# A change to a kernel

A Trainium2 kernel in raw Bass. Each change is traced through the code before it is run; then its result is given, and at the end why.

## The inputs

From the reference program:

~~~python
D_MODEL = 1024
BATCH = 1
SEQ = 256
DEPTH = 2
HEAD_DIM = D_MODEL // 8
DILATED_CONFIGS = ((128, 1), (512, 4), (2048, 16))
N_GROUPS = len(DILATED_CONFIGS)
N_SLOT_HEADS = 4
N_ATTN_HEADS = N_GROUPS * N_SLOT_HEADS
QKV_WIDTH = 3 * N_ATTN_HEADS * HEAD_DIM
ATTN_WIDTH = N_SLOT_HEADS * HEAD_DIM
N_MEM = 256
N_MEM_HEADS = 4
MEM_WIDTH = N_MEM_HEADS * HEAD_DIM
N_FOURIER_GROUPS = 4
FOURIER_GROUP_DIM = HEAD_DIM
FOURIER_WIDTH = N_FOURIER_GROUPS * FOURIER_GROUP_DIM
MIX_WIDTH = ATTN_WIDTH + MEM_WIDTH
D_FF = ((8 * D_MODEL // 3 + 255) // 256) * 256
N_EXPERTS = 8
TOP_K = 2
D_FF_EXPERT = 7 * D_MODEL // 2
ALPHA = (2.0 * DEPTH) ** 0.25
BETA = (8.0 * DEPTH) ** -0.25
LN_EPS = 1e-5
NEG_INF = -1e30
N_EVEN = (DEPTH + 1) // 2
N_ODD = DEPTH // 2
kernel_name = "hybrid_dilated_fourier_memory_moe_encoder"
~~~

The reference program's inputs, by name, type and shape:

~~~text
x: float32 [1, 256, 1024]
mem: float32 [1, 256, 1024]
a_w_in: float32 [1, 1024, 5120]
a_w_mem_kv: float32 [1, 1024, 1024]
a_w_out: float32 [1, 1024, 1024]
a_ln1_g: float32 [1, 1024]
a_ln1_b: float32 [1, 1024]
a_ffn_gate: float32 [1, 1024, 2816]
a_ffn_up: float32 [1, 1024, 2816]
a_ffn_down: float32 [1, 2816, 1024]
a_ln2_g: float32 [1, 1024]
a_ln2_b: float32 [1, 1024]
b_w_in: float32 [1, 1024, 1024]
b_fourier_g: float32 [1, 4, 128]
b_w_mem_kv: float32 [1, 1024, 1024]
b_w_out: float32 [1, 1024, 1024]
b_ln1_g: float32 [1, 1024]
b_ln1_b: float32 [1, 1024]
b_router_w: float32 [1, 1024, 8]
b_router_b: float32 [1, 8]
b_moe_gate: float32 [1, 8, 1024, 3584]
b_moe_up: float32 [1, 8, 1024, 3584]
b_moe_down: float32 [1, 8, 3584, 1024]
b_ln2_g: float32 [1, 1024]
b_ln2_b: float32 [1, 1024]
~~~

## The kernel

This version passes the check below. Parts that the changes do not touch are left out, as marked.

~~~python
import concourse.bass as bass
from concourse import mybir
from contextlib import ExitStack
def hybrid_encoder(nc, t):
    f32, f32r, i32 = mybir.dt.float32, mybir.dt.float32r, mybir.dt.int32
    ALU, ACT, AX = mybir.AluOpType, mybir.ActivationFunctionType, mybir.AxisListType
    P = 128
    _, S, D = t["x"].shape
    TT = S // P
    KC = D // P
    NM = t["mem"].shape[1]
    HD = D // 8
    NS = 4
    NG = 3
    AW = NS * HD
    FF = t["a_ffn_gate"].shape[2]
    NE, FE = t["b_moe_gate"].shape[1], t["b_moe_gate"].shape[3]
    PW = 512
    UNIT = 2048
    SCALE = float(HD) ** -0.5
    DEPTH = 2
    ALPHA = (2.0 * DEPTH) ** 0.25
    EPS = 1e-5
    NH = NG * NS
    assert (P, TT, KC, NM, AW) == (128, 2, 8, S, PW)
    PANEL = KC * PW // UNIT
    PROJ = t["a_w_in"].shape[2] // PW
    U_MEM_A = 0
    U_MEM_B = U_MEM_A + 2 * PANEL
    U_IN_A = U_MEM_B + 2 * PANEL
    U_OUT_A = U_IN_A + PROJ * PANEL
    U_FFN = U_OUT_A + 2 * PANEL
    FULL = FF // PW
    REST = FF - FULL * PW
    assert KC * REST == UNIT
    U_FFN_DOWN = U_FFN + FULL * 2 * PANEL + 2
    FCH = FF // P
    U_IN_B = U_FFN_DOWN + FCH // 2
    U_OUT_B = U_IN_B + 2 * PANEL
    U_MOE = U_OUT_B + 2 * PANEL
    STEPS = FE // PW
    STEP_U = 6
    EXP_U = STEPS * STEP_U
    PASS_U = NE * EXP_U
    R = 6
    RD = 3
    CAP = P
    ctx = ExitStack()
    with ctx:
        base = (nc.sbuf_base + 31) // 32 * 32
        SLOT = UNIT * 4
        def at(name, shape, dt, off):
            return nc.alloc_sbuf_tensor_at(name, shape, dt, offset=base + off)
        RAW = at("RAW", [P, R, UNIT], f32, 0)
        HI = at("HI", [P, R, UNIT], f32r, R * SLOT)
        EXT = (R + RD) * SLOT
        EXT2 = EXT + RD * SLOT
        LOD = at("LOD", [P, RD, UNIT], f32r, EXT2)
        LOE = at("LOE", [P, RD, UNIT], f32r, EXT2 + RD * SLOT)
        REST0 = EXT2 + 2 * RD * SLOT
        EXTB = EXT2 + RD * SLOT
        QKT = at("QKT", [P, 2 * NH, S], f32, EXT)
        V = at("V", [P, TT, NG * AW], f32, EXTB)
        TAIL = EXTB + TT * NG * AW * 4
        STG = at("STG", [P, 2, TT, PW], f32, TAIL)
        PT = at("PT", [P, 8, P], f32, TAIL)
        MASK = at("MASK", [P, TT, PW], f32, TAIL + 8192)
        HTH = at("HTH", [P, FCH, S], f32r, EXT)
        HTL = at("HTL", [P, FCH, S], f32r, EXTB)
        UF = at("UF", [P, TT, PW], f32, EXT)
        DFTP = at("DFTP", [P, TT, 2 * S], f32, EXT + 4096)
        DFTC = at("DFTC", [P, 2, P], f32, EXT + 8192)
        FA = at("FA", [P, NS, 2 * S], f32, EXT + 9216)
        FG = at("FG", [P, AW], f32, EXT + 17408)
        STGB = at("STGB", [P, TT, PW], f32, EXTB + 2 * SLOT)
        PTB = at("PTB", [P, 4, P], f32, EXTB + 2 * SLOT + 4096)
        X = at("X", [P, TT, D], f32, REST0)
        XTH = at("XTH", [P, KC, S], f32r, REST0 + 8192)
        XTL = at("XTL", [P, KC, S], f32r, REST0 + 16384)
        MIXH = at("MIXH", [P, KC, S], f32r, REST0 + 8192)
        MIXL = at("MIXL", [P, KC, S], f32r, REST0 + 16384)
        M0 = REST0 + 24576
        MEMX = at("MEMX", [P, TT, D], f32, RD * 0 + EXT)
        MTH = at("MTH", [P, KC, S], f32r, M0)
        MTL = at("MTL", [P, KC, S], f32r, M0 + 8192)
        PR = at("PR", [P, 2, TT, PW], f32, M0)
        LNG = at("LNG", [P, D], f32, M0)
        LNB = at("LNB", [P, D], f32, M0 + 4096)
        SIG = at("SIG", [P, TT, PW], f32, M0 + 8192)
        HB = at("HB", [P, TT, PW], f32, M0 + 12288)
        M1 = M0 + 16384
        QMT = at("QMT", [P, NS, S], f32, M1)
        KMT = [at("KMT0", [P, NS, S], f32, M1 + 4096), at("KMT1", [P, NS, S], f32, M1 + 8192)]
        VM = [at("VM0", [P, TT, PW], f32, M1 + 12288), at("VM1", [P, TT, PW], f32, M1 + 16384)]
        C0 = M1 + 20480
        IDN = at("IDN", [P, P], f32, C0)
        SM = at("SM", [P, 152], f32, C0 + 512)
        C1 = C0 + 512 + 608
        XG = at("XG", [P, TT, D], f32, REST0 + 8192)
        XEH = at("XEH", [P, KC, CAP], f32r, M0)
        XEL = at("XEL", [P, KC, CAP], f32r, M0 + 4096)
        ESIG = at("ESIG", [P, PW], f32, M0 + 8192)
        EH = at("EH", [P, PW], f32, M0 + 10240)
        EHTH = at("EHTH", [P, PW // P, CAP], f32r, M0 + 12288)
        EHTL = at("EHTL", [P, PW // P, CAP], f32r, M0 + 14336)
        YH = at("YH", [P, D], f32r, M1)
        YL = at("YL", [P, D], f32r, M1 + 4096)
        Y = at("Y", [P, D], f32, M1)
        CURS = at("CURS", [P, TT, CAP], f32r, M1 + 8192)
        CURT = at("CURT", [P, TT, P], f32r, M1 + 9216)
        IOT = at("IOT", [P, P], f32, C1)
        TRI = at("TRI", [P, 2 * P], f32, C1 + 512)
        RTH = at("RTH", [P, KC, S], f32r, REST0 + 16384)
        RTL = at("RTL", [P, KC, S], f32r, M0 + 8192)
        RW = at("RW", [P, KC, NE], f32, C1 + 1536)
        RWP = at("RWP", [P, KC, P], f32r, M1 + 4096)
        LT = at("LT", [2 * NE, S], f32, M1 + 8192)
        RB = at("RB", [P, NE], f32, C1 + 1792)
        RC = at("RC", [P, TT, NE, NE], f32, M1 + 1024)
        RC2 = at("RC2", [P, TT, NE, NE], f32, M1 + 1536)
        RC3 = at("RC3", [P, TT, NE, NE], f32, M1 + 2048)
        LOWM = at("LOWM", [P, NE, NE], f32, C1 + 1824)
        RS = at("RS", [P, 8, TT, NE], f32, M1 + 2816)
        POSC = at("POSC", [P, TT, 2, NE + 1], f32, M1 + 11776)
        CURC = at("CURC", [P, TT, 2], f32, M1 + 11936)
        CNT = at("CNT", [1, 8], f32, M1 + 11968)
        NP_ = at("NP_", [1, 8], i32, M1 + 12000)
        CG = at("CG", [P, 1], f32, M1 + 12064)
        EARLY = [at("EARLY0", [P, UNIT], f32, M1 + 12288), at("EARLY1", [P, UNIT], f32, REST0 + 16384)]
        LNG4 = at("LNG4", [P, D], f32, REST0 + 16384)
        LNB4 = at("LNB4", [P, D], f32, REST0 + 20480)
        MX, NMX, SUM, RSUM = SM[:, 0:2], SM[:, 2:4], SM[:, 4:6], SM[:, 6:8]
        MXB, NMXB, SUMB, RSUMB = SM[:, 8:10], SM[:, 10:12], SM[:, 12:14], SM[:, 14:16]
        BN = SM[:, 16:64].rearrange("p (t s) -> p t s", t=2)
        MV = SM[:, 64:68].rearrange("p (t s) -> p t s", t=2)
        VE, RSTD = SM[:, 68:70], SM[:, 70:72]
        FBN = SM[:, 72:120].rearrange("p (g s) -> p g s", g=8)
        FMV = SM[:, 120:136].rearrange("p (g s) -> p g s", g=8)
        FVE, FRS = SM[:, 136:144], SM[:, 144:152]
        PS = ctx.enter_context(nc.psum_tensor("PS", [P, 8, PW], f32))
        def sem(name):
            return ctx.enter_context(nc.semaphore(name))
        raw_in = [sem(f"raw_in{i}") for i in range(R)]
        early_in = [sem("early_in0"), sem("early_in1")]
        hi_done = sem("hi_done")
        lo_done = sem("lo_done")
        used = sem("used")
# ... lines 148 to 167 left out
        gat_done, xeh_done, xel_done = sem("gat_done"), sem("xeh_done"), sem("xel_done")
# ... lines 169 to 175 left out
        def rows(w, k0, k1, c0, cn):
            return w[k0 * P:k1 * P, bass.ds(c0, cn)].rearrange("(c p) n -> p c n", p=P)
        def panel_units(w, c0):
            return [rows(w, 4 * h, 4 * h + 4, c0, PW) for h in range(PANEL)]
        def out_units(w):
            return [rows(w, 4 * h, 4 * h + 4, n * PW, PW) for h in range(2) for n in range(2)]
# ... lines 182 to 197 left out
        assert len(dense_units) == U_MOE
        def expert_unit(kind, e, p, h):
            if kind == "down":
                w = t["b_moe_down"][0, e, bass.ds(p * PW + h * 2 * P, 2 * P), :]
                return w.rearrange("(c p) n -> p c n", p=P)
            w = t["b_moe_gate" if kind == "gate" else "b_moe_up"]
            return w[0, e, 4 * h * P:(4 * h + 4) * P, bass.ds(p * PW, PW)].rearrange("(c p) n -> p c n", p=P)
        GATE_UP = [("gate", 0), ("gate", 1), ("up", 0), ("up", 1)]
        DOWN = [("down", 0), ("down", 1)]
        def slot_of(o):
            return (U_MOE + o) % R, (U_MOE + o) // R + 1
        EARLY_U = EXP_U - 2
        EARLY_E = 1
        def split_slot(o):
            return (o + RD) % R
        def lo_slot(s):
            return LOD[:, s] if s < RD else LOE[:, s - RD]
        F_MEM, F_X = 0, 4
        F_K = 8
        F_X1 = F_K + 2 * 9
        F_H = F_X1 + 4
        F_X2 = F_H + 2 * (FULL + 1)
        F_QB = F_X2 + 4
        F_X3 = F_QB + 2
        TH = {F_MEM: 0, F_X: 4, F_X1: 8, F_H: 12, F_X2: 12 + 2 * (FULL + 1), F_X3: 16 + 2 * (FULL + 1)}
        def fbank(f):
            return PS[:, 4 + f % 4]
        def fill_view(f, dst):
            c, w = dst.shape[1], dst.shape[2]
            return fbank(f)[:, 0:c * w].rearrange("p (c w) -> p c w", w=w)
        KPAN = {0: (0, KMT[0]), 2: (1, KMT[1])}
# ... lines 229 to 231 left out
        PAN_OUT_A, PAN_B, PAN_OUT_B = 14, 14, 16
        JOBS = [("slot", h, h) for h in range(NS)] + [("mem0", h, NS + h) for h in range(NS)]
        JOBS += [("mem1", h, NS + h) for h in range(NS)]
        JOBS_A, JOBS_B = range(0, 2 * NS), range(2 * NS, 3 * NS)
        def width(j):
            return PW if JOBS[j][0] == "slot" else S
        def blocks(j):
            out = [(tt, kt * P) for kt in range(TT) for tt in range(TT)]
            if JOBS[j][0] == "slot":
                out += [(tt, grp * P) for grp in (2, 3) for tt in range(TT)]
            return out
        def score_bank(j, tt):
            if j in JOBS_A:
                return PS[:, 2 * (j % 2) + tt, 0:width(j)]
            return PS[:, 4 + j % 2, tt * S:(tt + 1) * S]
        def scores_of(j):
            if j in JOBS_A:
                return PS[:, 2 * (j % 2):2 * (j % 2) + 2, 0:width(j)]
            return PS[:, 4 + j % 2].rearrange("p (t s) -> p t s", t=TT)
        def prob_blocks(j):
            if j in JOBS_A:
                return PS[:, 4:6].rearrange("p b n -> p (b n)")[:, 0:len(blocks(j)) * P]
            return PS[:, 6]
        def prob_sbuf(j):
            return (PT if j in JOBS_A else PTB)[:, 0:len(blocks(j)), :].rearrange("p b n -> p (b n)")
        O_FOURIER = 2 * NS
        def o_index(j):
            return j if j < O_FOURIER else j + NS
        def out_bank(i):
            if i < O_FOURIER:
                return PS[:, 6 + i % 2, 0:S]
            if i < O_FOURIER + NS:
                return PS[:, i - O_FOURIER, 0:S]
            return PS[:, 7, 0:S]
        def half_bank(half, tt):
            return half * 2 + tt
        @block.sync
        def _(sp):
            sp.dma_start(IDN[:, :], t["c_ident"]).then_inc(idn_in, 16)
            for u, src in enumerate(dense_units):
                if u == 1:
# ... lines 273 to 275 left out
                elif u == 2:
                    sp.dma_start(X[:, :, :], t["x"][0].rearrange("(p t) d -> p t d", t=TT)).then_inc(x_in, 16)
                if u >= R:
                    sp.wait_ge(lo_done, u - R + 1)
                c = src.shape[1]
                sp.dma_start(RAW[:, u % R].rearrange("p (c n) -> p c n", c=c), src).then_inc(raw_in[u % R], 16)
            def load(ub, kind, e, p, h, o):
                sp.wait_ge(lo_done, ub + (o - R + 1))
                s, _turn = slot_of(o)
                c = 2 if kind == "down" else 4
                sp.dma_start(RAW[:, s].rearrange("p (c n) -> p c n", c=c),
                             expert_unit(kind, e, p, h)).then_inc(raw_in[s], 16)
            def early(h):
                src = expert_unit("down", EARLY_E, STEPS - 1, h)
                sp.dma_start(EARLY[h][:, :].rearrange("p (c n) -> p c n", c=2), src).then_inc(early_in[h], 16)
            def expert(q, e):
                ub = q * PASS_U + e * EXP_U + U_MOE
                for i, (kind, h) in enumerate(GATE_UP):
                    load(ub, kind, e, 0, h, i)
                def panel(p, prev, up, early_buffers=False):
                    for i, (kind, h) in enumerate(GATE_UP):
                        load(up, kind, e, p, h, 4 + i)
                    load(up, "down", e, prev, 0, 8)
                    if early_buffers:
                        sp.wait_ge(o_done, 4 * NS)
                        early(0)
                    load(up, "down", e, prev, 1, 9)
                    if early_buffers:
                        sp.wait_ge(lg_done, 1)
                        early(1)
                first = 1
                if q == 0 and isinstance(e, int) and e == 0:
                    panel(1, 0, ub, True)
                    first = 2
                with sp.Fori(first, STEPS) as p:
                    panel(p, p - 1, ub + (p - 1) * STEP_U)
                if not (q == 0 and isinstance(e, int) and e == EARLY_E):
                    for i, (kind, h) in enumerate(DOWN):
                        load(ub, kind, e, STEPS - 1, h, EARLY_U + i)
            expert(0, 0)
            expert(0, EARLY_E)
            with sp.Fori(EARLY_E + 1, NE) as e:
                expert(0, e)
            sp.wait_ge(route_done, 1)
            n_pass = sp.value_load(NP_[0:1, 0:1], min_val=1, max_val=2)
            with sp.If(n_pass > 1):
                with sp.Fori(0, NE) as e:
                    expert(1, e)
            sp.wait_ge(lo_done, U_MOE + (EARLY_E + 1) * EXP_U)
            sp.dma_start(LNG4[:, :], t["b_ln2_g"][0].partition_broadcast(P)).then_inc(ln4_in, 16)
            sp.dma_start(LNB4[:, :], t["b_ln2_b"][0].partition_broadcast(P)).then_inc(ln4_in, 16)
            for tt in range(TT):
                sp.wait_ge(x_done, 6 + tt + 1)
                sp.dma_start(t["out"][0].rearrange("(p t) d -> p t d", t=TT)[:, tt, :], X[:, tt, :]).then_inc(out_done, 16)
            sp.wait_ge(out_done, 16 * TT)
        @block.gpsimd
        def _(gp):
            gp.wait_ge(used, 4)
            gp.dma_start(MASK[:, :, :], t["c_mask"]).then_inc(mask_in, 16)
            norms = [("a_ln1_g", "a_ln1_b", ol_done, 2 * NS),
# ... lines 336 to 354 left out
        def _(act):
            def hi(u):
                act.wait_ge(raw_in[u % R], 16 * (u // R + 1))
                if u >= RD:
                    act.wait_ge(used, u - RD + 1)
                nc.scalar.activation(HI[:, u % RD], RAW[:, u % R], ACT.Copy).then_inc(hi_done, 1)
            def hi_fill(f, dst):
                act.wait_ge(tp_done, f + 1)
                nc.scalar.activation(dst, fill_view(f, dst), ACT.Copy).then_inc(th_done, 1)
            def hi_fills(f0, dst, js=range(2 * TT)):
                for j in js:
                    tt, k = divmod(j, 2)
                    hi_fill(f0 + j, dst[:, 4 * k:4 * k + 4, tt * P:(tt + 1) * P])
            def panel_out(n, dst, lo_bank):
                u = 2 * n if n < PAN_B else U_IN_B + 2 * (n - PAN_B)
                act.wait_ge(used, u + PANEL)
                if n in KPAN and KPAN[n][0] >= 2:
                    act.wait_ge(tp_done, F_K + 2 * (KPAN[n][0] - 1))
                nc.scalar.activation(dst, PS[:, lo_bank:lo_bank + 2], ACT.Copy).then_inc(pan_free, 1)
            def exps(j):
                act.wait_ge(mx_done, j + 1)
                b, w = j % 2, width(j)
                nmx, total = (NMX, SUM) if b == 0 else (NMXB, SUMB)
                for tt in range(TT):
                    nc.scalar.activation(PR[:, b, tt, 0:w], PR[:, b, tt, 0:w], ACT.Exp, bias=nmx[:, tt:tt + 1],
                                         scale=SCALE, accum_out=total[:, tt:tt + 1]).then_inc(ex_done, 1)
            def probs_t(j):
                act.wait_ge(ptp_done, j + 1)
                if j > 0:
                    act.wait_ge(o_done, o_index(j - 1) + 1)
                nc.scalar.activation(prob_sbuf(j), prob_blocks(j), ACT.Copy).then_inc(pt_done, 1)
            def job_hi(j):
                mix_hi(o_index(j), JOBS[j][2])
            def mix_hi(i, chunk):
                act.wait_ge(o_done, i + 1)
                nc.scalar.activation(MIXH[:, chunk, :], out_bank(i), ACT.Copy).then_inc(oh_done, 1)
            def deviation(k, tt):
                act.wait_ge(var_done, TT * k + tt + 1)
                nc.scalar.activation(RSTD[:, tt:tt + 1], VE[:, tt:tt + 1], ACT.Sqrt).then_inc(sd_done, 1)
            def hi_first(o):
                s, turn = slot_of(o)
                act.wait_ge(raw_in[s], turn * 16)
                nc.scalar.activation(HI[:, split_slot(o)], RAW[:, s], ACT.Copy).then_inc(hi_done, 1)
# ... lines 398 to 430 left out
            def sigmoids(p, w):
                act.wait_ge(used, U_FFN + 4 * p + (2 if p < FULL else 1))
                if p > 0:
                    act.wait_ge(h_done, p)
                for tt in range(TT):
                    nc.scalar.activation(SIG[:, tt, 0:w], PS[:, tt, 0:w], ACT.Sigmoid).then_inc(sig_done, 1)
            def hidden_hi(p, c):
                for tt in range(TT):
                    hi_fill(F_H + 2 * p + tt, HTH[:, 4 * p:4 * p + c, tt * P:(tt + 1) * P])
# ... lines 440 to 490 left out
            deviation(2, 0)
            act.wait_ge(used, U_MOE)
            hi_fills(F_X3, RTH, range(0, 2))
            deviation(2, 1)
# ... lines 495 to 500 left out
            nc.scalar.activation(X[:, :, :], XG[:, :, :], ACT.Copy, scale=ALPHA).then_inc(xs_done, 1)
            def hi_expert(ub, turns, o, all_turns=False):
                s, turn = slot_of(o)
                if not all_turns and o % R >= EARLY_U % R:
                    turn -= 1
                act.wait_ge(raw_in[s], (turns + turn) * 16)
                act.wait_ge(used, ub + (o - R + 1))
                nc.scalar.activation(HI[:, split_slot(o)], RAW[:, s], ACT.Copy).then_inc(hi_done, 1)
            def hi_early(h):
                act.wait_ge(early_in[h], 16)
                act.wait_ge(used, U_MOE + EARLY_E * EXP_U + EARLY_U + (h - R + 1))
                nc.scalar.activation(HI[:, split_slot(EARLY_U + h)], EARLY[h][:, :], ACT.Copy).then_inc(hi_done, 1)
            def gathered_hi(gb):
                for k in range(2):
                    act.wait_ge(gat_done, gb + k + 1)
                    nc.scalar.activation(XEH[:, 4 * k:4 * k + 4, :].rearrange("p c s -> p (c s)"), PS[:, 5 + k],
                                         ACT.Copy).then_inc(xeh_done, 1)
            def y_hi():
                for half in range(2):
                    nc.scalar.activation(YH[:, half * PW:(half + 1) * PW], PS[:, 2 + half], ACT.Copy,
                                         scale=CG[:, 0:1]).then_inc(yh_done, 1)
            def expert(q, e, back=None, all_turns=False, early=False):
                ub = q * PASS_U + e * EXP_U + U_MOE
                te = q * (PASS_U // R) + e * (EXP_U // R)
                st = q * NE * STEPS + e * STEPS
                def sigmoid(u, step, o):
                    act.wait_ge(used, u + (o + 1))
                    nc.scalar.activation(ESIG[:, :], PS[:, 0], ACT.Sigmoid).then_inc(esig_done, 1)
                def hidden_hi_e(step):
                    act.wait_ge(et_done, step + 1)
                    nc.scalar.activation(EHTH[:, :, :].rearrange("p c s -> p (c s)"), PS[:, 4],
                                         ACT.Copy).then_inc(eth_done, 1)
                if back is not None:
                    hi_expert(ub, te, 0, all_turns)
                    hi_expert(ub, te, 1, all_turns)
                    act.wait_ge(used, ub)
                    y_hi()
                    hi_expert(ub, te, 2, all_turns)
                    hi_expert(ub, te, 3, all_turns)
                    hi_expert(ub, te, 4, all_turns)
                if back is None:
                    hi_expert(ub, te, 6, all_turns)
                sigmoid(ub, st, 1)
                for o in ((7, 8) if back is None else (5, 6, 7, 8)):
                    hi_expert(ub, te, o, all_turns)
                hidden_hi_e(st)
                sigmoid(ub, st + 1, 5)
                act.wait_ge(ct_done, q * NE + e + 1)
                nc.scalar.activation(CURT[:, :, :].rearrange("p t s -> p (t s)"), PS[:, 5, 0:2 * P],
                                     ACT.Copy).then_inc(ctt_done, 1)
                nc.scalar.activation(CG[:, :], PS[:, 5, 2 * P:2 * P + 1], ACT.Copy).then_inc(ctt_done, 1)
                hi_expert(ub, te, 9, all_turns)
                with act.Fori(2, STEPS) as p:
                    up, tp = ub + (p - 1) * STEP_U, te + (p - 1)
                    for o in (4, 5, 6, 7, 8):
                        hi_expert(up, tp, o, all_turns)
                    hidden_hi_e(st + p - 1)
                    sigmoid(up, st + p, 5)
                    hi_expert(up, tp, 9, all_turns)
                for h in range(2):
                    if early:
                        hi_early(h)
                    else:
                        hi_expert(ub, te, EARLY_U + h, all_turns)
                hidden_hi_e(st + STEPS - 1)
                gathered_hi(e * 2 + (q * 18 + 2))
            gathered_hi(0)
            expert(0, 0, all_turns=True)
            expert(0, EARLY_E, 0, all_turns=True, early=True)
            with act.Fori(EARLY_E, NE - 1) as b:
                expert(0, b + 1, b)
            act.wait_ge(route_done, 1)
            n_pass = act.value_load(NP_[0:1, 0:1], min_val=1, max_val=2)
            with act.If(n_pass > 1):
                gathered_hi(18)
                with act.Fori(0, NE) as e:
                    expert(1, e, e + (NE - 1))
            act.wait_ge(used, n_pass * PASS_U + U_MOE)
            act.wait_ge(ctt_done, n_pass * (2 * NE))
            for half in range(2):
                nc.scalar.activation(Y[:, half * PW:(half + 1) * PW], PS[:, 2 + half], ACT.Copy,
# ... lines 582 to 585 left out
        def _(dve):
            chain = [0]
            def link(ins):
                mark(ins)
                settle()
            def mark(ins):
                chain[0] += 1
                ins.then_inc(v_chain, 1)
            def settle(n=None):
                dve.wait_ge(v_chain, chain[0] if n is None else n)
            def lo(u):
                dve.wait_ge(hi_done, u + 1)
                nc.vector.tensor_tensor(LOD[:, u % RD], RAW[:, u % R], HI[:, u % RD].bitcast(f32),
                                        ALU.subtract).then_inc(lo_done, 1)
            def lo_fills(f0, hi_t, lo_t, k0=0, c=4, n=2 * TT, js=None):
                for j in (range(n) if js is None else js):
                    tt, k = divmod(j, 2) if n == 2 * TT else (j, k0)
                    f = f0 + j
                    s0 = next(b for b in sorted(TH, reverse=True) if b <= f)
                    sl = (slice(None), slice(4 * k, 4 * k + c), slice(tt * P, (tt + 1) * P))
                    dve.wait_ge(th_done, TH[s0] + f - s0 + 1)
                    nc.vector.tensor_tensor(lo_t[sl], fill_view(f, lo_t[sl]), hi_t[sl].bitcast(f32),
                                            ALU.subtract).then_inc(tp_free, 1)
            def transposed_panel(f0, dst):
                for b in range(2):
                    dve.wait_ge(tp_done, f0 + b + 1)
                    d = dst[:, 2 * b:2 * b + 2, :]
                    nc.vector.tensor_copy(d, fill_view(f0 + b, d)).then_inc(tp_free, 1)
# ... lines 614 to 627 left out
            def maxima(j):
                mx, nmx = (MX, NMX) if j % 2 == 0 else (MXB, NMXB)
                dve.wait_ge(sc_free, j + 1)
                link(nc.vector.tensor_reduce(mx, PR[:, j % 2, :, 0:width(j)], AX.X, ALU.max))
                nc.vector.tensor_scalar(nmx, mx, -SCALE, None, ALU.mult).then_inc(mx_done, 1)
            def normalise(j):
                b, w = j % 2, width(j)
                total, r = (SUM, RSUM) if b == 0 else (SUMB, RSUMB)
                dve.wait_ge(ex_done, TT * (j + 1))
                link(nc.vector.reciprocal(r, total))
                for tt in range(TT):
                    nc.vector.tensor_scalar(PR[:, b, tt, 0:w], PR[:, b, tt, 0:w], r[:, tt:tt + 1], None,
                                            ALU.mult).then_inc(pn_done, 1)
            def job_lo(j):
                mix_lo(o_index(j), JOBS[j][2])
            def mix_lo(i, chunk):
                dve.wait_ge(oh_done, i + 1)
                nc.vector.tensor_tensor(MIXL[:, chunk, :], out_bank(i), MIXH[:, chunk, :].bitcast(f32),
                                        ALU.subtract).then_inc(ol_done, 1)
            def lo_first(o):
                dve.wait_ge(hi_done, U_MOE + o + 1)
                nc.vector.tensor_tensor(lo_slot(split_slot(o)), RAW[:, slot_of(o)[0]], HI[:, split_slot(o)].bitcast(f32),
                                        ALU.subtract).then_inc(lo_done, 1)
            def residual(k, tt, units):
                dve.wait_ge(*((sum_done, k + 1) if tt == 0 else (used, units)))
                for half in range(2):
                    x = X[:, tt, half * PW:(half + 1) * PW]
                    mark(nc.vector.scalar_tensor_tensor(out=x, in0=x, scalar=ALPHA, in1=PS[:, half_bank(half, tt)],
                                                        op0=ALU.mult, op1=ALU.add))
# ... lines 657 to 681 left out
            def x_halves(tt):
                return [X[:, tt, half * PW:(half + 1) * PW] for half in range(2)]
# ... lines 684 to 722 left out
            def gated(p, w):
                dve.wait_ge(sig_done, TT * (p + 1))
                nc.vector.tensor_tensor(SIG[:, :, 0:w], PS[:, 0:2, 0:w], SIG[:, :, 0:w], ALU.mult).then_inc(gs_done, 1)
            def hidden(p, w):
                dve.wait_ge(used, U_FFN + 4 * p + (4 if p < FULL else 2))
                dve.wait_ge(gs_done, p + 1)
                if p > 0:
                    dve.wait_ge(tp_done, F_H + 2 * p)
                nc.vector.tensor_tensor(HB[:, :, 0:w], PS[:, 2:4, 0:w], SIG[:, :, 0:w], ALU.mult).then_inc(h_done, 1)
            def hidden_lo(p, c):
                lo_fills(F_H + 2 * p, HTH, HTL, k0=p, c=c, n=TT)
# ... lines 734 to 835 left out
            link(nc.vector.tensor_reduce(rank, RC[:, :, :, :], AX.X, ALU.add))
            nc.vector.tensor_scalar(sel, rank, 1.5, None, ALU.is_lt).then_inc(le_done, 1)
            dve.wait_ge(ex8_done, 1)
            dve.wait_ge(le_done, 1)
# ... lines 840 to 850 left out
            def slot_map(e, n):
                nc.vector.tensor_copy(CURC[:, :, :], POSC[:, :, :, bass.ds(e, 1)].rearrange("p t k o -> p t (k o)")
                                      ).then_inc(cur_col, 1)
                dve.wait_ge(cur_col, n + 1)
                for tt in range(TT):
                    nc.vector.tensor_scalar(CURS[:, tt, :], IOT[:, :], CURC[:, tt, 0:1], None,
                                            ALU.is_equal).then_inc(cur_done, 1)
            def lo_expert(ub, o):
                s, _turn = slot_of(o)
                dve.wait_ge(hi_done, ub + (o + 1))
                nc.vector.tensor_tensor(lo_slot(split_slot(o)), RAW[:, s], HI[:, split_slot(o)].bitcast(f32),
                                        ALU.subtract).then_inc(lo_done, 1)
            def lo_early(h):
                dve.wait_ge(hi_done, U_MOE + EARLY_E * EXP_U + EARLY_U + h + 1)
                s = split_slot(EARLY_U + h)
                nc.vector.tensor_tensor(lo_slot(s), EARLY[h][:, :], HI[:, s].bitcast(f32),
                                        ALU.subtract).then_inc(lo_done, 1)
            def gathered_lo(gb):
                for k in range(2):
                    chunks = slice(4 * k, 4 * k + 4)
                    dve.wait_ge(xeh_done, gb + (k + 1))
                    nc.vector.tensor_tensor(XEL[:, chunks, :].rearrange("p c s -> p (c s)"), PS[:, 5 + k],
                                            XEH[:, chunks, :].rearrange("p c s -> p (c s)").bitcast(f32),
                                            ALU.subtract).then_inc(xel_done, 1)
            def y_lo(n):
                for half in range(2):
                    cols = slice(half * PW, (half + 1) * PW)
                    dve.wait_ge(yh_done, n + (half + 1))
                    nc.vector.scalar_tensor_tensor(out=YL[:, cols], in0=PS[:, 2 + half], scalar=CG[:, 0:1],
                                                   in1=YH[:, cols].bitcast(f32), op0=ALU.mult,
                                                   op1=ALU.subtract).then_inc(yl_done, 1)
            def send_back(n):
                for i in range(4):
                    tt, half = divmod(i, 2)
                    x = X[:, tt, half * PW:(half + 1) * PW]
                    dve.wait_ge(scat_done, n + (i + 1))
                    nc.vector.tensor_tensor(x, x, PS[:, 4 + i], ALU.add).then_inc(acc_done, 1)
            def expert(q, e, back=None, early=False):
                ub = q * PASS_U + e * EXP_U + U_MOE
                st = q * NE * STEPS + e * STEPS
                tn = q * NE + e
                def gated_e(step):
                    dve.wait_ge(esig_done, step + 1)
                    nc.vector.tensor_tensor(ESIG[:, :], PS[:, 0], ESIG[:, :], ALU.mult).then_inc(egs_done, 1)
                def hidden_e(u, step, o):
                    dve.wait_ge(used, u + (o + 1))
                    dve.wait_ge(egs_done, step + 1)
                    nc.vector.tensor_tensor(EH[:, :], PS[:, 1], ESIG[:, :], ALU.mult).then_inc(eh_done, 1)
                def hidden_lo_e(step):
                    dve.wait_ge(eth_done, step + 1)
                    nc.vector.tensor_tensor(EHTL[:, :, :].rearrange("p c s -> p (c s)"), PS[:, 4],
                                            EHTH[:, :, :].rearrange("p c s -> p (c s)").bitcast(f32),
                                            ALU.subtract).then_inc(etl_done, 1)
                if back is not None:
                    lo_expert(ub, 0)
                    lo_expert(ub, 1)
                    y_lo(back * 2)
                    lo_expert(ub, 2)
                    lo_expert(ub, 3)
                    lo_expert(ub, 4)
                if back is None:
                    lo_expert(ub, 6)
                    gated_e(st)
                else:
                    gated_e(st)
                    lo_expert(ub, 5)
                    send_back(back * 4)
                    lo_expert(ub, 6)
                hidden_e(ub, st, 3)
                lo_expert(ub, 7)
                lo_expert(ub, 8)
                hidden_lo_e(st)
                gated_e(st + 1)
                dve.wait_ge(ct_done, tn + 1)
                slot_map(e + 1, tn + (q + 1))
                lo_expert(ub, 9)
                with dve.Fori(2, STEPS) as p:
                    up = ub + (p - 1) * STEP_U
                    lo_expert(up, 4)
                    hidden_e(up, st + p - 1, 4 - STEP_U + 3)
                    for o in (5, 6, 7, 8):
                        lo_expert(up, o)
                    hidden_lo_e(st + p - 1)
                    gated_e(st + p)
                    lo_expert(up, 9)
                last = (lambda h: lo_early(h)) if early else (lambda h: lo_expert(ub, EARLY_U + h))
                last(0)
                hidden_e(ub, st + STEPS - 1, EXP_U - 5)
                last(1)
                hidden_lo_e(st + STEPS - 1)
                gathered_lo(e * 2 + (q * 18 + 2))
            slot_map(0, 0)
            lo_first(4)
            gathered_lo(0)
            lo_first(5)
            dve.wait_ge(xs_done, 1)
            expert(0, 0)
            expert(0, EARLY_E, 0, early=True)
            with dve.Fori(EARLY_E, NE - 1) as b:
                expert(0, b + 1, b)
            dve.wait_ge(route_done, 1)
            n_pass = dve.value_load(NP_[0:1, 0:1], min_val=1, max_val=2)
            with dve.If(n_pass > 1):
                dve.wait_ge(gat_done, 18)
                nc.vector.tensor_scalar(POSC[:, :, 0, :], POSC[:, :, 0, :], -float(CAP), None,
                                        ALU.add).then_inc(shift_done, 1)
                dve.wait_ge(shift_done, 1)
                slot_map(0, NE + 1)
                gathered_lo(18)
                with dve.Fori(0, NE) as e:
                    expert(1, e, e + (NE - 1))
            for tt in range(TT):
                norm(3, tt, LNG4, LNB4, [PS[:, 4 + 2 * tt + half] for half in range(2)], X)
        @block.tensor
        def _(pe):
            def three(out, xh, xl, wh, wl, first, last):
                nc.tensor.matmul(out, xh, wh, start=first, stop=False)
                nc.tensor.matmul(out, xh, wl, start=False, stop=False)
                return nc.tensor.matmul(out, xl, wh, start=False, stop=last)
            def fills(f0, src, n=2 * TT):
                for j in range(n):
                    tt, k = divmod(j, 2)
                    fill(f0 + j, [src[:, tt, (4 * k + i) * P:(4 * k + i + 1) * P] for i in range(4)])
            def fill(f, blocks):
                if f >= 4:
                    pe.wait_ge(tp_free, f - 3)
                for i, blk in enumerate(blocks):
                    last = nc.tensor.transpose(fbank(f)[:, i * P:(i + 1) * P], blk, IDN[:, :])
                last.then_inc(tp_done, 1)
            def panel_fills(f0, stg):
                for b in range(2):
                    fill(f0 + b, [stg[:, tt, h * HD:(h + 1) * HD] for h in (2 * b, 2 * b + 1) for tt in range(TT)])
            def unit(u, xh, xl, k0, c, banks, first, last):
# ... lines 984 to 986 left out
                wl = LOD[:, u % RD].rearrange("p (c n) -> p c n", c=c)
                pe.wait_ge(lo_done, u + 1)
                for i in range(c):
                    for half in range(len(banks)):
                        for tt in range(TT):
                            tok, col = slice(tt * P, (tt + 1) * P), slice(half * n, (half + 1) * n)
                            ins = three(PS[:, banks[half] + tt, 0:n], xh[:, k0 + i, tok], xl[:, k0 + i, tok],
                                        wh[:, i, col], wl[:, i, col], first and i == 0, last and i == c - 1)
                ins.then_inc(used, 1)
            def tile_fills(f0, src, n_norm, tt):
                pe.wait_ge(x_done, TT * n_norm + tt + 1)
                for k in range(2):
                    fill(f0 + 2 * tt + k, [src[:, tt, (4 * k + i) * P:(4 * k + i + 1) * P] for i in range(4)])
# ... lines 1000 to 1033 left out
            def panel(u, xh, xl, bank):
                unit(u, xh, xl, 0, 4, (bank,), True, False)
                unit(u + 1, xh, xl, 4, 4, (bank,), False, True)
# ... lines 1037 to 1051 left out
            def probs_t(j):
                pe.wait_ge(pn_done, TT * (j + 1))
                if j > 0:
                    pe.wait_ge(pt_done, j)
                for b, (tt, col) in enumerate(blocks(j)):
                    last = nc.tensor.transpose(prob_blocks(j)[:, b * P:(b + 1) * P], PR[:, j % 2, tt, col:col + P],
                                               IDN[:, :])
                last.then_inc(ptp_done, 1)
# ... lines 1060 to 1080 left out
            def out_unit(u0, k):
                unit(u0 + k, MIXH, MIXL, 4 * (k // 2), 4, (2 * (k % 2),), k < 2, k >= 2)
# ... lines 1083 to 1135 left out
            def hidden_fills(p, c):
                pe.wait_ge(h_done, p + 1)
                for tt in range(TT):
                    fill(F_H + 2 * p + tt, [HB[:, tt, i * P:(i + 1) * P] for i in range(c)])
# ... lines 1140 to 1215 left out
            nc.tensor.matmul(PS[0:1, 2, 2 * NE:3 * NE], ones[:, 0:1], sel[:, 1, :], start=False,
                             stop=True).then_inc(pos_done, 1)
            pe.wait_ge(route_done, 1)
            def gather(cur):
                pe.wait_ge(cur_done, cur)
                for c in range(KC):
                    for tt in range(TT):
                        last = nc.tensor.matmul(PS[:, 5 + c // 4, (c % 4) * P:(c % 4 + 1) * P],
                                                XG[:, tt, c * P:(c + 1) * P], CURS[:, tt, :].bitcast(f32),
                                                start=(tt == 0), stop=(tt == TT - 1))
                    if c % 4 == 3:
                        last.then_inc(gat_done, 1)
            def scatter():
                for i in range(4):
                    tt, half = divmod(i, 2)
                    cols = slice(half * PW, (half + 1) * PW)
                    nc.tensor.matmul(PS[:, 4 + i], CURT[:, tt, :], YH[:, cols], start=True, stop=False)
                    nc.tensor.matmul(PS[:, 4 + i], CURT[:, tt, :], YL[:, cols], start=False, stop=True
                                     ).then_inc(scat_done, 1)
            def expert_in(ub, o, k0, bank):
                s = split_slot(o)
                wh = HI[:, s].rearrange("p (c n) -> p c n", c=4)
                wl = lo_slot(s).rearrange("p (c n) -> p c n", c=4)
                pe.wait_ge(lo_done, ub + (o + 1))
                for i in range(4):
                    last = three(PS[:, bank], XEH[:, k0 + i, :], XEL[:, k0 + i, :], wh[:, i, :], wl[:, i, :],
                                 k0 + i == 0, k0 + i == KC - 1)
                last.then_inc(used, 1)
            def expert_down(ub, o, first, last_panel):
                for h in range(2):
                    s = split_slot(o + h)
                    wh = HI[:, s].rearrange("p (c n) -> p c n", c=2)
                    wl = lo_slot(s).rearrange("p (c n) -> p c n", c=2)
                    pe.wait_ge(lo_done, ub + (o + h + 1))
                    for i in range(2):
                        for half in range(2):
                            cols = slice(half * PW, (half + 1) * PW)
                            last = three(PS[:, 2 + half], EHTH[:, 2 * h + i, :], EHTL[:, 2 * h + i, :],
                                         wh[:, i, cols], wl[:, i, cols], first and h == 0 and i == 0,
                                         last_panel and h == 1 and i == 1)
                    last.then_inc(used, 1)
            def hidden_t(step):
                pe.wait_ge(eh_done, step + 1)
                for i in range(PW // P):
                    last = nc.tensor.transpose(PS[:, 4, i * P:(i + 1) * P], EH[:, i * P:(i + 1) * P], IDN[:, :])
                last.then_inc(et_done, 1)
            def expert(q, e, back=None):
                ub = q * PASS_U + e * EXP_U + U_MOE
                st = q * NE * STEPS + e * STEPS
                tn = q * NE + e
                gn = e * 2 + (q * 18 + 1)
                pe.wait_ge(xel_done, gn)
                expert_in(ub, 0, 0, 0)
                pe.wait_ge(xel_done, gn + 1)
                expert_in(ub, 1, 4, 0)
                expert_in(ub, 2, 0, 1)
                expert_in(ub, 3, 4, 1)
                if back is not None:
                    pe.wait_ge(yl_done, back * 2 + 2)
                    scatter()
                pe.wait_ge(egs_done, st + 1)
                expert_in(ub, 4, 0, 0)
                expert_in(ub, 5, 4, 0)
                if back is not None:
                    pe.wait_ge(acc_done, back * 4 + 8)
                hidden_t(st)
                pe.wait_ge(cur_done, (tn + (q + 1)) * TT)
                for tt in range(TT):
                    nc.tensor.transpose(PS[:, 5, tt * P:(tt + 1) * P], CURS[:, tt, :].bitcast(f32), IDN[:, :])
                for tt in range(TT):
                    last = nc.tensor.matmul(PS[:, 5, TT * P:TT * P + 1], CURS[:, tt, :].bitcast(f32),
                                            CURC[:, tt, 1:2], start=(tt == 0), stop=(tt == TT - 1))
                last.then_inc(ct_done, 1)
                expert_in(ub, 6, 0, 1)
                expert_in(ub, 7, 4, 1)
                pe.wait_ge(etl_done, st + 1)
                expert_down(ub, 8, True, False)
                with pe.Fori(2, STEPS) as p:
                    up = ub + (p - 1) * STEP_U
                    pe.wait_ge(egs_done, st + p)
                    expert_in(up, 4, 0, 0)
                    expert_in(up, 5, 4, 0)
                    hidden_t(st + p - 1)
                    expert_in(up, 6, 0, 1)
                    expert_in(up, 7, 4, 1)
                    pe.wait_ge(etl_done, st + p)
                    expert_down(up, 8, False, False)
                hidden_t(st + STEPS - 1)
                gather((tn + (q + 2)) * TT)
                pe.wait_ge(etl_done, st + STEPS)
                expert_down(ub, EXP_U - 2, False, True)
            gather(TT)
            expert(0, 0)
            with pe.Fori(0, NE - 1) as b:
                expert(0, b + 1, b)
            n_pass = pe.value_load(NP_[0:1, 0:1], min_val=1, max_val=2)
            with pe.If(n_pass > 1):
                pe.wait_ge(xeh_done, 18)
                pe.wait_ge(xel_done, 18)
                gather((NE + 2) * TT)
                with pe.Fori(0, NE) as e:
                    expert(1, e, e + (NE - 1))
            pe.wait_ge(acc_done, n_pass * (4 * NE))
            pe.wait_ge(xel_done, n_pass * 18)
            for i in range(4):
                tt, half = divmod(i, 2)
                cols = slice(half * PW, (half + 1) * PW)
# ... lines 1323 to 1325 left out
                nc.tensor.matmul(PS[:, 4 + i], CURT[:, tt, :].bitcast(f32), Y[:, cols], start=False,
                                 stop=True).then_inc(fscat_done, 1)
def _constants(shapes):
    import numpy as np
# ... lines 1330 to 1362 left out
def kernel(**inputs):
# ... lines 1364 to 1370 left out
    for name, a in given.items():
        arrays[f"in_{name}"] = a
        tensors[name] = nc.dram_tensor(f"in_{name}", a.shape, mybir.dt.from_np(a.dtype), kind="ExternalInput").ap()
    tensors["out"] = nc.dram_tensor("out_0", given["x"].shape, mybir.dt.float32, kind="ExternalOutput").ap()
# ... lines 1375 to 1378 left out
~~~

## The check

Each version is built for the chip and then run in the instruction-level simulator with its race detector on. The run must end, and the outputs must be finite and agree with the reference within bounds. A version can fail by a data race, a semaphore race, a deadlock, NaN or inf, wrong values, a read of memory that it has not written, or a refusal by the build. The simulator fills memory that was never written with NaN and refuses most reads of bytes that still belong to an earlier tile.

## Change 1, to the kernel above

~~~diff
--- before.py
+++ after.py
@@ -207,7 +207,7 @@
         def slot_of(o):
             return (U_MOE + o) % R, (U_MOE + o) // R + 1
         EARLY_U = EXP_U - 2
-        EARLY_E = 1
+        GATHERS = 2 * NE
         def split_slot(o):
             return (o + RD) % R
         def lo_slot(s):
@@ -286,7 +286,7 @@
                 sp.dma_start(RAW[:, s].rearrange("p (c n) -> p c n", c=c),
                              expert_unit(kind, e, p, h)).then_inc(raw_in[s], 16)
             def early(h):
-                src = expert_unit("down", EARLY_E, STEPS - 1, h)
+                src = expert_unit("down", NE - 1, STEPS - 1, h)
                 sp.dma_start(EARLY[h][:, :].rearrange("p (c n) -> p c n", c=2), src).then_inc(early_in[h], 16)
             def expert(q, e):
                 ub = q * PASS_U + e * EXP_U + U_MOE
@@ -309,19 +309,19 @@
                     first = 2
                 with sp.Fori(first, STEPS) as p:
                     panel(p, p - 1, ub + (p - 1) * STEP_U)
-                if not (q == 0 and isinstance(e, int) and e == EARLY_E):
+                if not (q == 0 and isinstance(e, int) and e == NE - 1):
                     for i, (kind, h) in enumerate(DOWN):
                         load(ub, kind, e, STEPS - 1, h, EARLY_U + i)
             expert(0, 0)
-            expert(0, EARLY_E)
-            with sp.Fori(EARLY_E + 1, NE) as e:
+            with sp.Fori(1, NE - 1) as e:
                 expert(0, e)
+            expert(0, NE - 1)
             sp.wait_ge(route_done, 1)
             n_pass = sp.value_load(NP_[0:1, 0:1], min_val=1, max_val=2)
             with sp.If(n_pass > 1):
                 with sp.Fori(0, NE) as e:
                     expert(1, e)
-            sp.wait_ge(lo_done, U_MOE + (EARLY_E + 1) * EXP_U)
+            sp.wait_ge(lo_done, U_MOE + PASS_U)
             sp.dma_start(LNG4[:, :], t["b_ln2_g"][0].partition_broadcast(P)).then_inc(ln4_in, 16)
             sp.dma_start(LNB4[:, :], t["b_ln2_b"][0].partition_broadcast(P)).then_inc(ln4_in, 16)
             for tt in range(TT):
@@ -508,7 +508,7 @@
                 nc.scalar.activation(HI[:, split_slot(o)], RAW[:, s], ACT.Copy).then_inc(hi_done, 1)
             def hi_early(h):
                 act.wait_ge(early_in[h], 16)
-                act.wait_ge(used, U_MOE + EARLY_E * EXP_U + EARLY_U + (h - R + 1))
+                act.wait_ge(used, U_MOE + (NE - 1) * EXP_U + EARLY_U + (h - R + 1))
                 nc.scalar.activation(HI[:, split_slot(EARLY_U + h)], EARLY[h][:, :], ACT.Copy).then_inc(hi_done, 1)
             def gathered_hi(gb):
                 for k in range(2):
@@ -519,7 +519,7 @@
                 for half in range(2):
                     nc.scalar.activation(YH[:, half * PW:(half + 1) * PW], PS[:, 2 + half], ACT.Copy,
                                          scale=CG[:, 0:1]).then_inc(yh_done, 1)
-            def expert(q, e, back=None, all_turns=False, early=False):
+            def expert(q, e, back=None, all_turns=False, last_one=False):
                 ub = q * PASS_U + e * EXP_U + U_MOE
                 te = q * (PASS_U // R) + e * (EXP_U // R)
                 st = q * NE * STEPS + e * STEPS
@@ -558,21 +558,22 @@
                     sigmoid(up, st + p, 5)
                     hi_expert(up, tp, 9, all_turns)
                 for h in range(2):
-                    if early:
+                    if last_one:
                         hi_early(h)
                     else:
                         hi_expert(ub, te, EARLY_U + h, all_turns)
                 hidden_hi_e(st + STEPS - 1)
-                gathered_hi(e * 2 + (q * 18 + 2))
+                if not last_one:
+                    gathered_hi(e * 2 + (q * GATHERS + 2))
             gathered_hi(0)
             expert(0, 0, all_turns=True)
-            expert(0, EARLY_E, 0, all_turns=True, early=True)
-            with act.Fori(EARLY_E, NE - 1) as b:
-                expert(0, b + 1, b)
+            with act.Fori(0, NE - 2) as b:
+                expert(0, b + 1, b, all_turns=True)
+            expert(0, NE - 1, NE - 2, all_turns=True, last_one=True)
             act.wait_ge(route_done, 1)
             n_pass = act.value_load(NP_[0:1, 0:1], min_val=1, max_val=2)
             with act.If(n_pass > 1):
-                gathered_hi(18)
+                gathered_hi(GATHERS)
                 with act.Fori(0, NE) as e:
                     expert(1, e, e + (NE - 1))
             act.wait_ge(used, n_pass * PASS_U + U_MOE)
@@ -861,7 +862,7 @@
                 nc.vector.tensor_tensor(lo_slot(split_slot(o)), RAW[:, s], HI[:, split_slot(o)].bitcast(f32),
                                         ALU.subtract).then_inc(lo_done, 1)
             def lo_early(h):
-                dve.wait_ge(hi_done, U_MOE + EARLY_E * EXP_U + EARLY_U + h + 1)
+                dve.wait_ge(hi_done, U_MOE + (NE - 1) * EXP_U + EARLY_U + h + 1)
                 s = split_slot(EARLY_U + h)
                 nc.vector.tensor_tensor(lo_slot(s), EARLY[h][:, :], HI[:, s].bitcast(f32),
                                         ALU.subtract).then_inc(lo_done, 1)
@@ -885,7 +886,7 @@
                     x = X[:, tt, half * PW:(half + 1) * PW]
                     dve.wait_ge(scat_done, n + (i + 1))
                     nc.vector.tensor_tensor(x, x, PS[:, 4 + i], ALU.add).then_inc(acc_done, 1)
-            def expert(q, e, back=None, early=False):
+            def expert(q, e, back=None, last_one=False):
                 ub = q * PASS_U + e * EXP_U + U_MOE
                 st = q * NE * STEPS + e * STEPS
                 tn = q * NE + e
@@ -933,30 +934,31 @@
                     hidden_lo_e(st + p - 1)
                     gated_e(st + p)
                     lo_expert(up, 9)
-                last = (lambda h: lo_early(h)) if early else (lambda h: lo_expert(ub, EARLY_U + h))
-                last(0)
+                final = (lambda h: lo_early(h)) if last_one else (lambda h: lo_expert(ub, EARLY_U + h))
+                final(0)
                 hidden_e(ub, st + STEPS - 1, EXP_U - 5)
-                last(1)
+                final(1)
                 hidden_lo_e(st + STEPS - 1)
-                gathered_lo(e * 2 + (q * 18 + 2))
+                if not last_one:
+                    gathered_lo(e * 2 + (q * GATHERS + 2))
             slot_map(0, 0)
             lo_first(4)
             gathered_lo(0)
             lo_first(5)
             dve.wait_ge(xs_done, 1)
             expert(0, 0)
-            expert(0, EARLY_E, 0, early=True)
-            with dve.Fori(EARLY_E, NE - 1) as b:
+            with dve.Fori(0, NE - 2) as b:
                 expert(0, b + 1, b)
+            expert(0, NE - 1, NE - 2, last_one=True)
             dve.wait_ge(route_done, 1)
             n_pass = dve.value_load(NP_[0:1, 0:1], min_val=1, max_val=2)
             with dve.If(n_pass > 1):
-                dve.wait_ge(gat_done, 18)
+                dve.wait_ge(gat_done, GATHERS)
                 nc.vector.tensor_scalar(POSC[:, :, 0, :], POSC[:, :, 0, :], -float(CAP), None,
                                         ALU.add).then_inc(shift_done, 1)
                 dve.wait_ge(shift_done, 1)
                 slot_map(0, NE + 1)
-                gathered_lo(18)
+                gathered_lo(GATHERS)
                 with dve.Fori(0, NE) as e:
                     expert(1, e, e + (NE - 1))
             for tt in range(TT):
@@ -1259,11 +1261,11 @@
                 for i in range(PW // P):
                     last = nc.tensor.transpose(PS[:, 4, i * P:(i + 1) * P], EH[:, i * P:(i + 1) * P], IDN[:, :])
                 last.then_inc(et_done, 1)
-            def expert(q, e, back=None):
+            def expert(q, e, back=None, last_one=False):
                 ub = q * PASS_U + e * EXP_U + U_MOE
                 st = q * NE * STEPS + e * STEPS
                 tn = q * NE + e
-                gn = e * 2 + (q * 18 + 1)
+                gn = e * 2 + (q * GATHERS + 1)
                 pe.wait_ge(xel_done, gn)
                 expert_in(ub, 0, 0, 0)
                 pe.wait_ge(xel_done, gn + 1)
@@ -1301,22 +1303,24 @@
                     pe.wait_ge(etl_done, st + p)
                     expert_down(up, 8, False, False)
                 hidden_t(st + STEPS - 1)
-                gather((tn + (q + 2)) * TT)
+                if not last_one:
+                    gather((tn + (q + 2)) * TT)
                 pe.wait_ge(etl_done, st + STEPS)
                 expert_down(ub, EXP_U - 2, False, True)
             gather(TT)
             expert(0, 0)
-            with pe.Fori(0, NE - 1) as b:
+            with pe.Fori(0, NE - 2) as b:
                 expert(0, b + 1, b)
+            expert(0, NE - 1, NE - 2, last_one=True)
             n_pass = pe.value_load(NP_[0:1, 0:1], min_val=1, max_val=2)
             with pe.If(n_pass > 1):
-                pe.wait_ge(xeh_done, 18)
-                pe.wait_ge(xel_done, 18)
+                pe.wait_ge(xeh_done, GATHERS)
+                pe.wait_ge(xel_done, GATHERS)
                 gather((NE + 2) * TT)
                 with pe.Fori(0, NE) as e:
                     expert(1, e, e + (NE - 1))
+                pe.wait_ge(xel_done, 2 * GATHERS + 2)
             pe.wait_ge(acc_done, n_pass * (4 * NE))
-            pe.wait_ge(xel_done, n_pass * 18)
             for i in range(4):
                 tt, half = divmod(i, 2)
                 cols = slice(half * PW, (half + 1) * PW)
~~~

### Trace

1. Hunks, in order.
- Constants: `EARLY_E` goes and `GATHERS = 2 * NE` = 16 arrives.
- SP: `early(h)` sources expert 7's last down panel. The skipped `DOWN` loads move to expert 7, which is peeled after `Fori(1, NE - 1)`. The wait before `LNG4`/`LNB4` becomes `U_MOE + PASS_U`.
- ACT: the `hi_early` threshold moves. `last_one` drops `gathered_hi`, experts 1 to 6 run with `all_turns=True`, and 18 becomes 16.
- DVE: the `lo_early` threshold moves, `gathered_lo` is dropped for the last expert, and the `gat_done` wait is 16.
- PE: the last pass-0 expert skips `gather`. The `gn` base changes, the waits in the `If` are 16, and the final `xel_done` wait moves into the `If` as 34.

2. Numbers. FE = 3584, so STEPS = 7, EXP_U = 42, PASS_U = 336 and EARLY_U = 40. R = 6, so EXP_U // R = 7 exactly.

3. Are the `raw_in` turns still right? Units 40 and 41 of expert 7 are the only pass-0 units that bypass `RAW`. ACT calls experts 0 to 7 with `all_turns=True`. Expert 7 reads units 0 to 39 through `hi_expert` and the last two through `hi_early`, so nothing has been skipped yet and `turns + turn` is exact. Pass 1 uses `all_turns=False`: for `o % R >= 4`, `turn -= 1`. Those residues share the slots of 40 and 41 because EXP_U and PASS_U are multiples of 6. Pass 1, o = 4, has te = 56 and one increment fewer. The count closes.

4. Does the SP condition fire? `isinstance(e, int) and e == NE - 1` sees the Python 7 in the peeled call. The loop covers 1 to 6 and `expert(0, 0)` loads normally. For pass 1, e is a register and q = 1, so the loads occur. `load` waits on `lo_done`, which `lo_early` still increments, so the unit count stays continuous: 336 increments in pass 0.

5. Do the early buffers survive until expert 7? They are filled during expert 0, as before, after `o_done` and `lg_done`. EARLY0 spans M1+12288 to M1+20480. Its neighbours in the expert phase are CURS (8192 to 9216), CURT (to 10240), POSC (11776 up), CURC, CNT, NP_ and CG (12064 to 12068); all end below it, and C0 begins at M1+20480. EARLY1 spans REST0+16384 to REST0+24576. XG ends at REST0+16384 and XEH starts at M0 = REST0+24576. The only printed later writers in that range are LNG4 and LNB4.

6. Can LNG4 overwrite EARLY1 too soon? SP waits `lo_done >= U_MOE + PASS_U`. Increment number U_MOE+336 is `lo_early(1)` of expert 7, which itself waited `hi_done` for ACT's read. Both readers are complete. Could this wait starve the last norm? `lo_done` reaches the value without needing LNG4, so no cycle appears.

7. Early thresholds. `hi_early(0)` waits `used >= U_MOE + 294 + 35`, and `lo_early(0)` waits `hi_done >= U_MOE + 294 + 41`. ACT's preceding unit is 39 (up = ub + 30, o = 9), so order is continuous. Unit 334's split slot was last used by unit 328, and that is the 329th `used` increment. It closes exactly.

8. Gather counts. Initial gather: 2. Experts 0 to 6 each add 2: total 16 = GATHERS. Expert 7 needs gn = 15 and gn + 1 = 16, which expert 6's `gathered_lo(14)` supplies. In pass 1, the `gather` before the loop gives 18; `gathered_hi(16)` waits 17 and 18; expert 0 has gn = 17 and 18, then `gathered_hi(18)` waits 19 and 20. The eight pass-1 experts all gather, giving 16 + 2 + 16 = 34 = `2 * GATHERS + 2`. No wait exceeds its supply.

9. Slot maps. Expert 7 still calls `slot_map(8, 8)`; POSC has NE + 1 columns, so index 8 is in bounds. `cur_col` reaches 9 and `cur_done` 18. Then `slot_map(0, 9)` makes 10 and 20, and PE's `gather((NE + 2) * TT)` waits 20. Counts hold.

10. What did the removed gather of expert 7 order? It made DVE's `gat_done >= 18` imply that PE had finished reading CURS from `slot_map(8)`. Now nobody on PE reads that map. The earlier CURS and CURC reads, the transposes and the CURC matmul of expert 7, complete before `ct_done`, which DVE awaits before `slot_map(8)`. What remains is DVE against DVE: the tensor_scalars of map 8 read CURC and write CURS, and `slot_map(0, 9)` rewrites both. Between them stand many DVE operations and `dve.wait_ge(shift_done, 1)`, on a later DVE instruction; the Trainium skill's PSUM page calls the VectorE queue strict FIFO. DVE's `eth_done` and `hi_done` waits also follow work that PE and ACT did on later DVE results. The POSC shift against the map-8 copy is closed by the `cur_col` wait of 9.

11. Removed final `xel_done` wait, one pass. PE's closing matmuls write banks 4 to 7. Which readers remain?
- Banks 5 and 6, gathered: `xel_done` 16 was awaited by expert 7's `gn + 1`, and each `gathered_lo` follows its `gathered_hi`.
- Bank 5, the CURT and CG copies by ACT: these precede ACT's sigmoid of step 2, and PE awaits `egs_done` of step 2 and beyond in the `Fori`. Ordered.
- Bank 4: hidden reads by ACT and DVE end at `etl_done, st + STEPS`, awaited before the last `expert_down`.
- Banks 4 to 7, send-back: `acc_done >= 4 * NE`, unchanged; seven send-backs give 28, and the passing `back * 4 + 8` implies four earlier increments.
Lines 1323 to 1325 are left out; even a matmul placed there before any wait on Y meets banks already free.

12. Two passes at the end: the last pass-1 gather's readers are awaited by 34 inside the `If`, after the loop. That replaces the role of the old 36.

13. Pass-1 entry without expert 7's gather. ACT overwrites XEH only after `gat_done` 17, and PE issues that gather after expert 7's last `expert_in` and `expert_down`. The skill states that MATMULs start and complete in program order, so XEH's readers are finished. PE's gather writes banks 5 and 6 after `xeh_done` and `xel_done` reach 16; the CURT copy is closed as in step 11.

14. Y and YH. `back` is 6 for expert 7, so `y_lo(12)` and `send_back(24)` follow the loop's 0 to 5. The closing Y waits for `used` of the whole pass and `ctt_done` 16, as before. CURT of expert 7 stays until pass-1 expert 0 has issued its scatter.

15. Names. `last` becomes `final` consistently, all printed `EARLY_E` uses are gone, and no operand changes engine or memory.

16. Weighing: no fault was found. The riskiest new access is EARLY1's long life against the LNG4 load, closed by `sp.wait_ge(lo_done, U_MOE + PASS_U)`; next is the DVE-only rewrite of CURS, closed by queue order and `shift_done`. The forecast is a pass.

Verdict before the run: it passes the check (chance of passing: 85 in 100).

### Result

The version passed the check.

## Why change 1 passed

A near version deadlocked:

~~~text
DeadlockException: Deadlock detected!
simulate(): machine quiescent with 9 timeline(s) still parked — deadlock:
  Core 0: DVE waits for ACT, ACT waits for PE, PE waits for DVE.
  The program has branches, so an instruction said to be still to come may never run.
  Core 0: DVE is stuck at I-2520 (TensorTensor, kernel.py:873): xeh_done (Sem162) is 2 and must be >= 3. ACT I-1266 (Activation, kernel.py:516) would add 1, but ACT is stuck at it; 7 more instructions would add to it.
[cut]
~~~

From that version to this one (the hunks that bear on the fault; 6 others are left out):

~~~diff
--- before.py
+++ after.py
@@ -1262,5 +1262,5 @@
                     last = nc.tensor.transpose(PS[:, 4, i * P:(i + 1) * P], EH[:, i * P:(i + 1) * P], IDN[:, :])
                 last.then_inc(et_done, 1)
-            def expert(q, e, back=None, last=False):
+            def expert(q, e, back=None, last_one=False):
                 ub = q * PASS_U + e * EXP_U + U_MOE
                 st = q * NE * STEPS + e * STEPS
@@ -1304,5 +1304,5 @@
                     expert_down(up, 8, False, False)
                 hidden_t(st + STEPS - 1)
-                if not last:
+                if not last_one:
                     gather((tn + (q + 2)) * TT)
                 pe.wait_ge(etl_done, st + STEPS)
@@ -1312,5 +1312,5 @@
             with pe.Fori(0, NE - 2) as b:
                 expert(0, b + 1, b)
-            expert(0, NE - 1, NE - 2, last=True)
+            expert(0, NE - 1, NE - 2, last_one=True)
             n_pass = pe.value_load(NP_[0:1, 0:1], min_val=1, max_val=2)
             with pe.If(n_pass > 1):
~~~

The change could most easily have broken in PE's `expert`, whose body assigns a local name: `last = nc.tensor.matmul(PS[:, 5, TT * P:TT * P + 1], ...)`, then `last.then_inc(ct_done, 1)`. The flag that decides the gather has a different name here, so `if not last_one:` still reads the argument, and experts 0 to 6 of pass 0 issue `gather((tn + (q + 2)) * TT)`.

In the near version the parameter was itself `last`. By `if not last:` the name held a matmul instruction, which counts as true (the stall at the third `xeh_done` bears this out), so every expert dropped its gather. Only `gather(TT)` ran, giving `gat_done` 2. After expert 0, ACT's `gathered_hi(2)` waits for `gat_done` 3, DVE's `gathered_lo(2)` for `xeh_done` 3, and PE's expert 1 for `xel_done` 3 (`gn` = 2 + 1). The message shows that cycle: DVE has `xeh_done` 2 and needs 3, and ACT is stuck at the activation that would add 1. The printed message does not name the `gat_done` and `xel_done` waits; they follow from the code.

The rule is Python's: an assignment in a function rebinds its parameter. It comes from the code. The near version's ACT and DVE lines are not printed, but the message has DVE stuck at the subtract of `gathered_lo` and ACT at the copy of `gathered_hi`, so both still emitted their side and only PE's gather was missing.

On a chip. No chip run of this version is shown, and a pass in the simulator leaves that open.

The trace in hindsight. Step 8 carries the pass: its counts (2 + 14 = 16, then 34) recount correctly, and they assume that PE's gathers are emitted. The name check that guarantees this is missing.

Step 15 stops short: "`last` becomes `final` consistently" is true of DVE's `expert`, the only place where the diff makes that rename. PE's `expert` still assigns `last` from a matmul, which the step does not mention; it is harmless because the flag is `last_one`.

The pass settles, for the simulator only, the doubt over the LNG4 load in step 6. The CURS rewrite in step 10, like the count of 34 in step 8, lies inside the `If` on `n_pass > 1`, and nothing printed shows that the run took that branch. Step 11 notes that the lines before the closing matmuls are left out.

To carry over. When a build-time flag is added as a parameter to a kernel-emitting Python function, check that the body does not assign the same name before the flag is tested, since a rebound flag can silently drop instructions that other engines wait for.
